# A change to a kernel

A Trainium2 kernel in Tile. Each change is traced through the code before it is run; then its result is given, and at the end why.

## The inputs

From the reference program:

~~~python
D_MODEL = 1024
BATCH = 1
SEQ = 512
DEPTH = 2
GRID_W = 64
CTX_LEN = 256
N_AB_LAYERS = (DEPTH + 1) // 2
N_C_LAYERS = DEPTH // 2
RW_HEADS = 8
RW_HEAD_DIM = 64
RW_DIM = RW_HEADS * RW_HEAD_DIM
DECAY_LORA = 64
ICLR_LORA = 64
GATE_LORA = 128
RW_COLS = 3 * RW_DIM + 2 * DECAY_LORA + 2 * ICLR_LORA + GATE_LORA
RW_SPLITS = (RW_DIM, 2 * RW_DIM, 3 * RW_DIM, 3 * RW_DIM + DECAY_LORA, 3 * RW_DIM + 2 * DECAY_LORA,
             3 * RW_DIM + 2 * DECAY_LORA + ICLR_LORA, 3 * RW_DIM + 2 * DECAY_LORA + 2 * ICLR_LORA)
LN_X_EPS = 64e-5
MLA_HEADS = 8
MLA_NOPE = 64
MLA_ROPE = 32
MLA_V = 64
MLA_QK = MLA_NOPE + MLA_ROPE
MLA_Q_RANK = 384
MLA_KV_RANK = 256
MLA_COLS = MLA_Q_RANK + MLA_KV_RANK + MLA_ROPE
AB_IN = RW_COLS + MLA_COLS
AB_OUT = RW_DIM + MLA_HEADS * MLA_V
GQA_HEADS = 16
GQA_KV_HEADS = 4
GQA_HEAD_DIM = 64
GQA_IN = (GQA_HEADS + 2 * GQA_KV_HEADS) * GQA_HEAD_DIM
N_EXPERTS = 16
N_GROUPS = 4
EXPERTS_PER_GROUP = N_EXPERTS // N_GROUPS
TOP_K = 2
~~~

The reference program's inputs, by name, type and shape:

~~~text
x: float32 [1, 512, 1024]
c: float32 [1, 1024]
ctx: float32 [1, 256, 1024]
c_ctx: float32 [1024]
ada_w: float32 [2, 1024, 6144]
ada_b: float32 [2, 6144]
norm1_g: float32 [2, 1024]
norm2_g: float32 [2, 1024]
ab_w_in: float32 [1, 1024, 2592]
ab_w_out: float32 [1, 1024, 1024]
rw_mu: float32 [1, 1920]
rw_w0: float32 [1, 2, 512]
rw_w2: float32 [1, 2, 64, 512]
rw_a0: float32 [1, 2, 512]
rw_a2: float32 [1, 2, 64, 512]
rw_k_k: float32 [1, 512]
rw_k_a: float32 [1, 512]
rw_r_k: float32 [1, 8, 64]
rw_g2: float32 [1, 128, 512]
rw_ln_w: float32 [1, 512]
rw_ln_b: float32 [1, 512]
mla_g_qa: float32 [1, 384]
mla_w_q_up: float32 [1, 384, 768]
mla_g_kva: float32 [1, 256]
mla_w_kv_up: float32 [1, 256, 1024]
mla_g_q: float32 [1, 96]
mla_g_k: float32 [1, 96]
gqa_w_in: float32 [1, 1024, 1536]
gqa_w_out: float32 [1, 1024, 1024]
gqa_g_q: float32 [1, 64]
gqa_g_k: float32 [1, 64]
router_w: float32 [1024, 16]
router_b: float32 [16]
moe_w_gate: float32 [2, 16, 1024, 256]
moe_w_up: float32 [2, 16, 1024, 256]
moe_w_down: float32 [2, 16, 256, 1024]
shared_w_gate: float32 [2, 1024, 256]
shared_w_up: float32 [2, 1024, 256]
shared_w_down: float32 [2, 256, 1024]
~~~

## The kernel

This version passes the check below. Parts that the changes do not touch are left out, as marked.

~~~python
import numpy as np
from contextlib import ExitStack, nullcontext
import concourse.bass as bass
import concourse.tile as tile
from concourse import mybir
F32=mybir.dt.float32; F32R=mybir.dt.float32r; I32=mybir.dt.int32
AF=mybir.ActivationFunctionType; ALU=mybir.AluOpType
PSUM=bass.MemoryType.PSUM; DRAM=bass.MemoryType.DRAM; SEG=[0]; CAP=1.4; PARTS=('ma', 'ga')
FI={9:(0,1),10:(3,4)}; TL=((2,),(5,))
CDEC=float(np.exp(np.float64(-0.5)))
def vw(ap, dims, off=0):
    return bass.AP(tensor=ap.tensor, offset=ap.offset+off, ap=[list(ap.ap[0])]+[list(d) for d in dims])
class Plan:
# ... lines 14 to 25 left out
        def tile(self,shape,dt,**k):
            t=self.pool.tile(shape,dt,**k)
            key=(id(self),k.get('tag') or k['name']); R=self.plan.slots.setdefault(key,[]); R.append(Plan.tid(t)); n=k.get('bufs',self.bufs)
            if len(R)>n: self.plan.prev[R[-1]]=R[-1-n]
            return t
    def __init__(self,tc,nc):
        self.tc,self.nc,self.on,self.slots,self.prev,self.pools=tc,nc,False,{},{},[]
# ... lines 33 to 36 left out
    def pool(self,p,bufs=1): self.pools.append(Plan.Pool(self,p,bufs)); return self.pools[-1]
# ... lines 38 to 48 left out
        ps,pn=x.ap[0]; ps=max(ps,1); p0=x.offset//ps; f0=x.offset%ps
# ... lines 50 to 53 left out
    def keep(self,eng,m,f,a,k):
# ... lines 55 to 62 left out
        for x,w in [(x,False) for x in ins]+[(x,True) for x in outs]:
# ... lines 64 to 67 left out
            R=self.acc.setdefault(nm,[])
# ... lines 69 to 121 left out
    def stop(self):
        self.on=False; ops=self.ops; N=len(ops)
# ... lines 124 to 138 left out
        while st:
# ... lines 140 to 151 left out
        while done<len(G):
            for e in self.ENG:
                while free[e]<=now and ready[e]:
# ... lines 155 to 163 left out
            nx=[]
            if fut: nx.append(fut[0][0])
            while wake and wake[0]<=now: heapq.heappop(wake)
            if wake: nx.append(wake[0])
            if not nx: break
            now=max(now,min(nx))
            while fut and fut[0][0]<=now:
# ... lines 171 to 182 left out
def rsqrt(nc,sp,x,n,scale,eps,name,bufs=2,e=None):
    e=e or nc.vector
    v=sp.tile([128,n],F32,name=name+"v",bufs=bufs); y=sp.tile([128,n],F32,name=name+"y",bufs=bufs); t=sp.tile([128,n],F32,name=name+"t",bufs=bufs)
    nc.vector.tensor_scalar(v,x,scale,eps,op0=ALU.mult,op1=ALU.add)
    nc.vector.tensor_scalar(y.bitcast(I32),v.bitcast(I32),1,None,op0=ALU.logical_shift_right)
    nc.vector.tensor_scalar(y.bitcast(I32),y.bitcast(I32),-1,MAGIC,op0=ALU.mult,op1=ALU.add)
    for _ in range(3):
        e.tensor_tensor(t,y,y,ALU.mult)
        if e is nc.gpsimd:
            e.tensor_tensor(t,t,v,ALU.mult); e.tensor_scalar(t,t,-0.5,1.5,op0=ALU.mult,op1=ALU.add); e.tensor_tensor(y,t,y,ALU.mult)
        else:
            e.scalar_tensor_tensor(t,t,-0.5,v,op0=ALU.mult,op1=ALU.mult); e.scalar_tensor_tensor(y,t,1.5,y,op0=ALU.add,op1=ALU.mult)
    return y
def rwkv(tc, nc, K, y, bon, sa):
    ident=K['ident']; W=6; NS=4; sp=pp=None; psum=None; last=[None]
# ... lines 198 to 200 left out
    def big(nm): return psum(nm) if pp is None else pp.tile([128,4,128],F32,tag="big",name=nm,bufs=4)
    def both(nm,tag,n): return pp.tile([128,2,4,64],F32,tag=tag,name=nm,bufs=n)
# ... lines 203 to 205 left out
    def ring(nm,sh,n):
        R=RG.setdefault(nm,[[],0]); i=R[1]%n; R[1]+=1
# ... lines 208 to 219 left out
    def prep(w,d):
        sp=sa; pre=U_.setdefault(w,[])
# ... lines 222 to 227 left out
        a=T4("a"); lora=((K['w2'],K['tw1'],K['w0h'],sg,d,big("psw")),(K['a2'],K['a1'],K['a0h'],a,1-d,big("psa")))
        for hp in range(4):
            for wt,x,_,_,g,ps in lora: nc.tensor.matmul(ps[:,hp,:],lhsT=wt[64*g:64*g+64,hp*128:(hp+1)*128],rhs=x[64*g:64*g+64,t0:t0+128],start=True,stop=True)
        for _,_,bias,o,_,ps in lora:
# ... lines 232 to 317 left out
                V.tensor_reduce(vw(Ts,[[16,n],[1,n]],o+16*n),t3,mybir.AxisListType.X,ALU.add)
            yield
        for ci in range(2):
            nc.sync.dma_start(blocks(TR[ci]),Ts[HS[ci]])
            for h,hs in enumerate(HS):
                nc.sync.dma_start(TQ[ci][hs,0:4],half(TR[ci],h,0,4)); nc.sync.dma_start(TP[ci][hs,4:8],half(TR[ci],h,4,4))
        yield
    def tmat(w,ci):
        Ad=U_[w,ci][0]; P,Q=TP[ci],TQ[ci]; f=lambda t: t.rearrange("p a b -> p (a b)")
        Aoff=sp.tile([128,2,4,2,64],F32,name="Aoff",bufs=1); ZZ=Aoff.rearrange("p d a b t -> p (d a b t)").rearrange("p (i d a t) -> p i d a t",i=2,d=2,a=4)
        for d in range(2): nc.vector.tensor_tensor(Aoff[:,d],vw(Ad[:,d],[[64,4],[0,2],[1,64]]),vw(K['moff'][d],[[0,4],[64,2],[1,64]]),ALU.mult)
        nc.vector.transpose(f(P[:,0:4]),f(Q[:,0:4])); nc.vector.transpose(f(Q[:,4:8]),f(P[:,4:8]))
        psG=bigm("psG")
        for d in range(2): mm(psG[:,d],lambda h,hp: Aoff[:,d,hp,h,:],lambda h,hp: Q[:,4*d+hp,:])
        L=Lb[0]
        for h,hs in enumerate(HS): nc.scalar.copy(L[hs,:,:,h],psG[hs])
        z=lambda d,hp: P[:,4*d+hp,:]; T=Tb[ci]; td=P.rearrange("p (d h) t -> p d h t",d=2)
        yield
        for i in range(3):
            psX=bigm("psX")
            for d in range(2): mm(psX[:,d],lambda h,hp: L[:,d,hp,h,:],lambda h,hp: z(d,hp))
            if i<2:
                Z=ZZ[:,i]; nc.vector.tensor_tensor(Z,psX,td,ALU.add); z=lambda d,hp,Z=Z: Z[:,d,hp,:]
                yield
            else:
                for h,hs in enumerate(HS): nc.vector.tensor_tensor(T[hs,:,:,h],psX[hs],td[hs],ALU.add)
        yield
    def chain(w,ci):
        _,rb,bkt=U_.pop((w,ci)); su=U_.pop((w,ci,'S')); T=Tb[ci]; pre=U_[w]
        nxs=U_.get((w+ci,1-ci,'S')); cs=[chunk(w,d,ci) for d in range(2)]
        if w+ci==0:
            for h,hs in enumerate(HS): nc.vector.memset(su[hs,:,h,0],0.0)
        psX=chm("cX")
        for d in range(2): mm(psX[:,d],lambda h,hp: pre[d][1][:,cs[d],h,hp,:],lambda h,hp: su[:,d,h,0,hp,:])
        X=sp.tile([128,2,4,64],F32,name="X",bufs=1); nc.scalar.copy(X,psX)
        yield
        psU=chm("cU")
        for d in range(2): mm(psU[:,d],lambda h,hp: T[:,d,hp,h,:],lambda h,hp: X[:,d,hp,:])
        for h,hs in enumerate(HS): nc.scalar.copy(su[hs,:,h,1],psU[hs])
        yield
        if nxs is not None:
            psS=chm("cS")
            for d in range(2):
                for hp in range(4):
                    for h,hs in enumerate(HS):
                        nc.tensor.matmul(psS[hs,d,hp,:],lhsT=bkt[:,d,hp,64*h:64*h+64],rhs=su[:,d,h,1,hp,:],start=True,stop=False,skip_group_check=True)
                        nc.tensor.matmul(psS[hs,d,hp,:],lhsT=ident[:,hs],rhs=su[:,d,h,0,hp,:],start=False,stop=True,skip_group_check=True)
            for h,hs in enumerate(HS):
                if ci==0: nc.scalar.copy(nxs[hs,:,h,0],psS[hs])
                else:
                    for d in range(2): nc.vector.tensor_tensor(nxs[hs,d,h,0],psS[hs,d],vw(U_[w+1][d][3][hs],[[1,4],[0,64]]),ALU.mult)
        psY=chm("cY")
        for h,hs in enumerate(HS):
            for i in range(8): d,hp=divmod(i,4); nc.tensor.matmul(psY[hs,d,hp,:],lhsT=su[hs,d,h,0,hp,:],rhs=pre[d][1][hs,cs[d],2,hp,:],start=i==0,stop=False,skip_group_check=True)
            for i in range(8): d,hp=divmod(i,4); hy=nc.tensor.matmul(psY[hs,d,hp,:],lhsT=su[:,d,h,1,hp,:],rhs=rb[:,d,h,hp,:],start=False,stop=True,skip_group_check=True)
        for d in range(2): addy(psY[:,d],win(w,d)*2+cs[d])
        if w+1<W: vload(w+1,ci)
        yield
    def steps(j):
        w,ci=divmod(j,2)
        u=units(w,ci)
        if ci==0:
            yield next(u); yield next(u)
            yield from prep(w,1)
            yield from u
        elif w+1<W:
            yield next(u); yield next(u)
            yield from prep(w+1,0)
            yield from u
        else: yield from u
    def rwout(w,room):
        t0=128*w; s=slice(t0,t0+128)
        yv=vw(y,[[768,4],[1,128]],t0); w4=lambda t: vw(t,[[128,4],[1,128]])
        (d,sq,v,bv),ps_,sp=room()
        g2,sel2,lnw,lnb=[K[n] for n in ('g2','sel2','lnw','lnb')]
        nc.sync.dma_start(w4(v),vw(K['vD'],[[768,4],[1,128]],t0))
        sg=sp.tile([128,128],F32,name="sgw",bufs=2); nc.sync.dma_start(sg,K['sgd'][:,s])
        ps=ps_("rm"); nc.tensor.matmul(ps,lhsT=K['bo64'],rhs=yv,start=True,stop=True)
        nc.vector.tensor_tensor(w4(d),yv,w4(ps),ALU.subtract)
        nc.scalar.activation(sq,d,AF.Square)
# ... lines 398 to 404 stand in the diff
        yield
        for q in range(4): nc.scalar.activation(d[:,128*q:128*q+128],d[:,128*q:128*q+128],AF.Identity,scale=lnw[:,q:q+1],bias=lnb[:,q:q+1])
        ps=ps_("rb")
        for q in range(4): nc.tensor.matmul(ps[:,128*q:128*q+128],lhsT=sel2[:,128*q:128*q+128],rhs=bon[:,s],start=True,stop=True)
        nc.vector.tensor_tensor(bv,ps,v,ALU.mult)
        nc.gpsimd.tensor_tensor(d,d,bv,ALU.add)
        yield
        ps=ps_("rg")
        for q in range(4): nc.tensor.matmul(ps[:,128*q:128*q+128],lhsT=g2[:,128*q:128*q+128],rhs=sg,start=True,stop=True)
        nc.vector.tensor_tensor(yv,w4(d),w4(ps),ALU.mult)
        yield
    def spare():
        A,B=[ring("BK",None,2).rearrange("p a b c d -> p (a b c d)") for _ in range(2)]
        return (A[:,0:512],A[:,512:1024],B[:,0:512],B[:,512:1024]),lambda nm: big(nm).rearrange("p a b -> p (a b)"),sp
    def outs(ws,room):
        for w in ws: yield from rwout(w,room)
    def tail(room): return merge(*[outs(ws,room) for ws in TL])
    def then(*gs):
        for g in gs: yield from g
    def thread():
        N=2*W
        vload(0,0); vload(0,1)
        yield from merge(tmat(0,0),then(prep(1,0),steps(2)))
        for j in range(N):
            g=[chain(*divmod(j,2))]
            if j+1<N: g.append(then(*([tinv(j//2+1)] if j%2 else []),tmat(*divmod(j+1,2))))
            if j+3<N: g.append(steps(j+3))
            if j in FI: g.append(outs(FI[j],spare))
            yield from merge(*g[::-1])
    def early(ps):
        nonlocal psum
        psum=ps; lm=sa.tile([128,256],F32,name="lm"); LM.append(lm); l3=lm.rearrange("p (a b) -> p a b",a=16)
        nc.gpsimd.memset(lm,1.0); nc.gpsimd.affine_select(l3,l3,[[1,16],[-1,16]],ALU.is_ge,0.0,base=0,channel_multiplier=0)
        TP.append(sa.tile([128,8,64],F32,name="TP0")); nc.gpsimd.memset(TP[0],0.0)
        for i in range(2):
            TR.append(K['dp'].tile([64,16,129],F32,name=f"tdr{i}"))
            for h,hs in enumerate(HS): nc.sync.dma_start(half(TR[i],h,0,8),TP[0][hs])
        TQ.append(sa.tile([128,8,64],F32,name="TQ0")); TP.append(sa.tile([128,8,64],F32,name="TP1")); TQ.append(sa.tile([128,8,64],F32,name="TQ1"))
        yield from then(prep(0,0),prep(0,1),units(0,0),units(0,1),tinv(0))
    def body(s,p):
        nonlocal sp,pp
        sp,pp=s,p
        for L,nm,n in ((Lb,"L",1),(Tb,"T",2)): L.extend(sp.tile([128,2,4,2,64],F32,name=f"{nm}{len(L)}") for _ in range(n))
        for t in Lb+Tb: nc.gpsimd.memset(t,0.0)
        return thread(),tail
    return early,body
def merge(*gs):
    live=[[g,1.0,0.0] if not isinstance(g,tuple) else [g[0],float(g[1]),0.0] for g in gs]
    while live:
        t=min(live,key=lambda x: x[2])
        SEG[0]+=1
        try: next(t[0]); t[2]+=1.0/t[1]
        except StopIteration: live.remove(t)
        yield
def run_all(g):
    for _ in g: pass
class Lazy(dict):
    def __missing__(self,k):
        self[k]=self.make[k](); return self[k]
def masks():
    out={}
    idx=np.arange(64); s=idx[:,None]; t=idx[None,:]
    for d in range(2):
        st=(s<t) if d==0 else (s>t); inc=(s<=t) if d==0 else (s>=t)
        off=st&((s//16)!=(t//16))
        b=np.zeros((2,64,2,64),np.float32)
        for h in range(2): b[h,:,h,:]=off
        out[f'moff{d}']=b.reshape(128,128)
        for n,m in (('mstr',st),('minc',inc)): out[f'{n}{d}']=np.concatenate([m,m],0).astype(np.float32)
    out['ident']=np.eye(128,dtype=np.float32)
    sm=np.ones((128,260),np.float32); sm[:,::65]=0; out['smask']=sm
    return out
EPS=1e-6
def pack_front(I):
    f=np.float32
    A=lambda x: np.ascontiguousarray(x,dtype=f)
    o={}
    o['xin']=A(np.concatenate([I['ctx'][0],I['x'][0]],0))
    c2=np.stack([I['c_ctx'],I['c'][0]],-1)
    cc=np.zeros((128,8,32),f); cc[:,:,:2]=c2.reshape(8,128,2).transpose(1,0,2)
    o['cT']=cc.reshape(128,256)
    o['ada_w']=A(I['ada_w'].reshape(2,8,128,3,4,2,256).transpose(0,3,2,1,5,4,6).reshape(2,3,128,8,2048))
    b=I['ada_b'].reshape(2,3,4,512); bb=np.zeros((2,3,128,512),f)
    for g in range(4):
        for c in range(2): bb[:,:,32*g+c]=b[:,:,g]
    o['ada_b']=bb
    w=I['ab_w_in'][0]; sw=lambda v,n: np.concatenate([v[...,:n],v[...,n+64:n+128],v[...,n:n+64],v[...,n+128:]],-1); w=sw(w,1664)
    o['w_rw']=A(w[:,:1920].reshape(8,128,15,128).transpose(2,1,0,3))
    o['w_mla']=A(w[:,1920:].reshape(8,128,2,336).transpose(2,1,0,3))
    fm=lambda v: np.asarray(v,f).reshape(-1,128).T
    par=[('n1g',fm(I['norm1_g'])),('n2g',fm(I['norm2_g'])),('mu',fm(sw(np.asarray(I['rw_mu'][0]),1664))),('w0',fm(I['rw_w0'][0])),('a0',fm(I['rw_a0'][0])),
         ('kk',fm(I['rw_k_k'][0])),('ka',fm(I['rw_k_a'][0])),('rk',fm(I['rw_r_k'][0])),('lnw',fm(I['rw_ln_w'][0])),('lnb',fm(I['rw_ln_b'][0])),
         ('gqa',fm(I['mla_g_qa'][0])),('gkva',fm(I['mla_g_kva'][0]))]
    off=0; PO={}
    for n,a in par: PO[n]=(off,a.shape[1]); off+=a.shape[1]
    o['par']=A(np.concatenate([a for _,a in par],1))
    o['w2']=A(I['rw_w2'][0].reshape(128,512)); o['a2']=A(I['rw_a2'][0][::-1].reshape(128,512))
    o['g2']=A(I['rw_g2'][0])
    s2=np.zeros((128,4,128),f)
    for q in range(4):
        for par in range(2): s2[32*q+par,q,par*64:par*64+64]=1
    o['sel2']=s2.reshape(128,512)
    return o
PAR=[('n1g',16),('n2g',16),('mu',15),('w0',8),('a0',8),('kk',4),('ka',4),('rk',4),('lnw',4),('lnb',4),('gqa',3),('gkva',2)]
PO={}; _o=0
for _n,_c in PAR: PO[_n]=(_o,_c); _o+=_c
NPAR=_o
def consts():
    m=masks(); cols=[]
    for n in ('ident','moff0','moff1','mstr0','mstr1','minc0','minc1','smask'): cols.append(m[n])
    bo=np.zeros((128,128),np.float32); bo[:64,:64]=1; bo[64:,64:]=1; cols.append(bo)
    hs=np.zeros((128,32),np.float32)
    for h in range(2): hs[64*h:64*h+64,h]=1
    cols.append(hs)
    return np.concatenate(cols,1)
CO={}; _o=0
for _n,_c in (('ident',128),('moff0',128),('moff1',128),('mstr0',64),('mstr1',64),('minc0',64),('minc1',64),('smask',260),('bones',128),('hsel',32)): CO[_n]=(_o,_c); _o+=_c
NCST=_o
def split(nc, hi, lo, src, e1, e2):
    e1(hi,src)
    return e2(lo,src,hi.bitcast(F32),ALU.subtract)
class Kn: pass
def setup(tc,nc,K,gp,D):
    ct=gp.tile([128,8,32],F32,name="ct"); nc.scalar.dma_start(ct.rearrange("p a b -> p (a b)"),D['cT'])
    K.sc=gp.tile([128,8,32],F32,name="sct")
    nc.scalar.activation(K.sc,ct,AF.Silu)
    cst=gp.tile([128,NCST],F32,name="cst"); nc.gpsimd.dma_start(cst,D['cst'])
    K.c={n:cst[:,o:o+c] for n,(o,c) in CO.items()}
    par=gp.tile([128,NPAR],F32,name="par"); nc.gpsimd.dma_start(par,D['par'])
    K.p={n:par[:,o:o+c] for n,(o,c) in PO.items()}
    K.ident=K.c['ident']
    K.eps=gp.tile([128,4],F32,name="epst")
    for i,v in enumerate((1e-6,1e-12,64e-5,0.0)): nc.vector.memset(K.eps[:,i:i+1],v)
    K.fm=[gp.tile([128,48,2],F32,name=f"fm{l}") for l in range(2)]
    K.ms=gp.tile([128,6,4],F32,name="ms"); K.rq=gp.tile([128,6,2],F32,name="rq")
    K.AB={}
def ada(tc,nc,K,l,groups,D,ring,pp,sp):
    for g in groups:
        ps=pp()
        for k in range(8):
            w=ring([128,2048],"adaw"); ld=nc.sync.dma_start(w,D['ada_w'][l,g,:,k,:])
            for q in range(4):
                    nc.tensor.matmul(ps[32*q:32*q+32,:],lhsT=K.sc[:,k,:],rhs=vw(w,[[1024,2],[1,256]],256*q),start=k==0,stop=k==7,skip_group_check=True,tile_position=(0,32*q))
        b=sp.tile([128,512],F32,name="adab"); nc.scalar.dma_start(b,D['ada_b'][l,g])
        r=sp.tile([128,512],F32,name="adar"); nc.vector.tensor_tensor(r,ps,b,ALU.add)
        pt=pp()
        for j in range(4): nc.tensor.transpose(pt[:,128*j:128*j+128],r[:,128*j:128*j+128],K.ident)
        nc.scalar.copy(K.fm[l][:,16*g:16*g+16,:].rearrange("p (q j) c -> p q j c",q=4),
                       vw(pt,[[32,4],[128,4],[1,2]]))
        nc.scalar.dma_start(K.rows[l,g],r)
    return ld
# ... lines 556 to 573 stand in the diff
            nc.scalar.copy(K.fm[l][:,16*g:16*g+16,:].rearrange("p (q j) c -> p q j c",q=4),
                           vw(pt,[[32,4],[128,4],[1,2]]))
            nc.sync.dma_start(K.rows[l,g],r)
def mkAB(nc,K,gp,l,which,scb,shb):
    A=gp.tile([128,8,2],F32,name=f"A{l}{which}")
    g=K.p['n1g' if which==1 else 'n2g'][:,8*l:8*l+8]
    nc.vector.tensor_scalar(A,K.fm[l][:,scb:scb+8,:],1.0,None,op0=ALU.add)
    nc.vector.tensor_tensor(A,A,vw(g,[[1,8],[0,2]]),ALU.mult)
    K.AB[l,which]=(A,K.fm[l][:,shb:shb+8,:])
def norm_T(tc,nc,K,A,B,tiles,seg,hi,lo,lf,pp):
    def tr():
        for k in range(8):
            for (c,t0,n) in seg:
                ps=pp()
                for j in range(n): nc.tensor.transpose(ps[:,128*j:128*j+128],tiles[t0+j][:,128*k:128*k+128],K.ident)
                (nc.scalar.copy if n>2 else nc.vector.tensor_copy)(lf[:,k,128*t0:128*(t0+n)],ps[:,:128*n])
    def mod():
        for k in range(8):
            for (c,t0,n) in seg:
                s=slice(128*t0,128*(t0+n))
                nc.scalar.activation(lf[:,k,s],lf[:,k,s],AF.Identity,scale=A()[:,k,c:c+1],bias=B()[:,k,c:c+1])
            split(nc,hi[:,k],lo[:,k],lf[:,k],nc.vector.tensor_copy,nc.vector.tensor_tensor)
            yield k
    return tr,mod
FB=3; LF=8; NQ=2
def front(tc,nc,K,D,rkk,vD,pm,Vd,sgd,lora,early):
    tw1,a1,w2,a2=lora
    with tc.tile_pool(reuse_waits="tile",name="fr",bufs=1) as sp, tc.tile_pool(reuse_waits="tile",name="frp",bufs=8-NQ,space=PSUM) as pp_, tc.tile_pool(reuse_waits="tile",name="frq",bufs=NQ,space=PSUM) as pq_:
        pp_,pq_=nc.pool(pp_,8-NQ),nc.pool(pq_,NQ)
        pp=lambda: pp_.tile([128,512],F32,name="ps")
        pq=lambda: pq_.tile([128,512],F32,name="psq")
        hi=sp.tile([128,8,768],F32R,name="hhi"); lo=sp.tile([128,8,768],F32R,name="hlo")
        LT=slice(256,768); CX=slice(0,256); FT=(12,13,14,4,5,6,7,0,1,2,3,8,9,10,11)
        def load3(src,v=lambda t: t):
            w=v(sw.tile([128,8,128],F32,name="w",bufs=FB)); nc.sync.dma_start(w,src)
            W=[v(sw.tile([128,8,128],F32R,name="w"+x,bufs=FB)) for x in "hl"]; split(nc,*W,w,nc.scalar.copy,nc.vector.tensor_tensor)
            return W
        def load(ft): return load3(D['w_rw'][ft])
        def wlat(half):
            return [[x[:,k] for x in W] for k0,n in ((0,3),(3,3),(6,2))
                    for W in (load3(D['w_mla'][half,:,k0:k0+n,:],lambda t: t.rearrange("p a b -> p (a b)")[:,:336*n].rearrange("p (k c) -> p k c",c=336)),) for k in range(n)]
        def inproj(W,p1,p2,ks):
            for ps,sl,n in ((p1,LT,512),(p2,CX,256)):
                for k in ks:
                    for j,(a,b) in enumerate(((W[0],hi),(W[0],lo),(W[1],hi))):
                        nc.tensor.matmul(ps[:,:n],lhsT=a[:,k,:],rhs=b[:,k,sl],start=k+j==0,stop=k==7 and j==2)
        pw=tc.tile_pool(reuse_waits="tile",name="frw",bufs=1); sw=nc.pool(pw.__enter__())
        with tc.tile_pool(reuse_waits="tile",name="frx",bufs=1) as sx:
            ring=lambda sh,nm: sx.tile(sh,F32,tag="adaw",name=nm,bufs=5)
            xT=sx.tile([128,8,768],F32,name="xT")
            xn=[sx.tile([128,1024],F32,name=f"xn{i}") for i in range(6)]
            for i in range(6): nc.sync.dma_start(xn[i],D['xin'][128*i:128*i+128,:])
            xss=sx.tile([128,6],F32,name="xss")
            for i,x in enumerate(xn):
                nc.scalar.activation(xT.rearrange("p a b -> p (a b)")[:,1024*i:1024*i+1024],x,AF.Square,accum_out=xss[:,i:i+1])
            r=rsqrt(nc,sx,xss,6,1.0/1024,EPS,"xr",1)
            for i,x in enumerate(xn):
                if i%2: nc.scalar.activation(x,x,AF.Copy,scale=r[:,i:i+1])
                else: nc.vector.tensor_scalar(x,x,r[:,i:i+1],None,op0=ALU.mult)
            tr,mod=norm_T(tc,nc,K,lambda:A,lambda:B,xn,[(1,2,4),(0,0,2)],hi,lo,xT,pp)
            tr()
            last=ada(tc,nc,K,0,[0],D,ring,pq,sx)
            mkAB(nc,K,K.gp,0,1,8,0)
            A,B=K.AB[0,1]
            with tc.issue_after(last.ins): head=[(ft,load(ft),pp(),pp()) for ft in FT[:3]]
            for k in mod():
                for _,w,p1,p2 in head: inproj(w,p1,p2,(k,))
        with tc.tile_pool(reuse_waits="tile",name="fry",bufs=1) as sy:
            mu1=sy.tile([128,15],F32,name="mu1"); nc.vector.tensor_scalar(mu1,K.p['mu'],-1.0,1.0,op0=ALU.mult,op1=ALU.add)
            kh=sy.tile([128,4],F32,name="kh"); nc.vector.tensor_scalar(kh,K.p['kk'],0.5,None,op0=ALU.mult)
            muh=sy.tile([128,15],F32,name="muh"); nc.vector.tensor_scalar(muh,K.p['mu'],0.5,None,op0=ALU.mult)
            for fi,ft in enumerate(FT):
                if fi<3: _,_,p1,p2=head[fi]
                else:
                    W=load(ft); p1=pp(); p2=pp(); inproj(W,p1,p2,range(8))
                if fi==LF:
                    for t,n in ((w2,'w2'),(a2,'a2')): nc.sync.dma_start(t,D[n])
                pb=sy.tile([128,771],F32,name="pb",bufs=2)
                nc.gpsimd.memset(vw(pb,[[257,2]]),0.0); nc.gpsimd.memset(pb[:,770:771],0.0)
                nc.scalar.copy(pb[:,258:770],p1); nc.scalar.copy(pb[:,1:257],p2[:,:256])
# ... lines 654 to 694 left out
        with tc.tile_pool(reuse_waits="tile",name="frz",bufs=1) as sy:
            sy=nc.pool(sy)
            def latent():
                for half in range(2):
                    W=WL if half==0 else wlat(1)
# ... lines 700 to 709 left out
            nc.start(); run_all(merge(latent(),early(lambda nm: pp().rearrange("p (a b) -> p a b",a=4)))); nc.stop()
            t=sy.tile([128,6,2],F32,name="mst"); nc.vector.tensor_tensor(t[:,:,0],K.ms[:,:,0],K.ms[:,:,1],ALU.add); nc.vector.tensor_scalar(t[:,:,1],K.ms[:,:,2],1.5,None,op0=ALU.mult)
            r=rsqrt(nc,sy,t.rearrange("p i c -> p (i c)"),12,1.0/384,EPS,"rqa",1)
# ... lines 713 to 798 left out
def mla(tc,nc,K,D,pm,oT,tail,mid):
    with tc.tile_pool(reuse_waits="tile",name="ml",bufs=1,side="right") as sp:
        sp=nc.pool(sp)
# ... lines 802 to 806 left out
        with tc.tile_pool(reuse_waits="tile",name="mlu",bufs=1) as su, tc.tile_pool(reuse_waits="tile",name="ro2",bufs=1,side="right") as sr, tc.tile_pool(reuse_waits="tile",name="mlp",bufs=1,space=PSUM) as pp_:
            su,sr,pp_=nc.pool(su),nc.pool(sr),nc.pool(pp_)
            pp=lambda nm,n: pp_.tile([128,512],F32,name=nm,bufs=n)
# ... lines 810 to 812 left out
            W={}
# ... lines 814 to 825 left out
            def room(): return [sr.tile([128,512],F32,name="ro"+x,bufs=2) for x in ("d","s","v","b")],lambda nm: pp("ro",1),sr
            def tiles():
              for i in range(6): yield from tile_(i)
            def tile_(i):
# ... lines 830 to 833 left out
                for j0,jn in ((0,3),(3,2)):
                    pt=pp("pt",2)
# ... lines 836 to 842 left out
                for u in range(2):
                    pq=pp("pq",3); j=0
# ... lines 845 to 850 left out
                for u in range(2):
                    pk=pp("pk",2); j=0
# ... lines 853 to 874 left out
                r8=rsqrt(nc,su,s8,16,1.0/96,EPS,"r8")
# ... lines 876 to 882 left out
        with tc.tile_pool(reuse_waits="tile",name="mla",bufs=1) as sa, tc.tile_pool(reuse_waits="tile",name="msc",bufs=2,space=PSUM) as psc, tc.tile_pool(reuse_waits="tile",name="mpt",bufs=2,space=PSUM) as ppt, tc.tile_pool(reuse_waits="tile",name="mpv",bufs=2,space=PSUM) as ppv:
# ... lines 884 to 905 left out
def outload(nc,D,wname,sw):
    def load(u):
        P=[]
        for k2 in range(4):
            w=sw.tile([128,2,512],F32,name="w",bufs=2); nc.sync.dma_start(w,D[wname][u,:,2*k2:2*k2+2])
            P.append([sw.tile([128,2,512],F32R,name="w"+y,bufs=4) for y in "hl"]); split(nc,*P[-1],w,nc.scalar.copy,nc.vector.tensor_tensor)
        return P
    return load
# ... lines 914 to 918 left out
def outproj(nc,K,load,W,oTs,l,xs,streams,sp,pq,half,after,ga):
    for u in range(2):
        if u: W=load(u)
# ... lines 922 to 962 left out
def moe_rows(nc,K,D,l,make,cs):
    g=make("n"); nc.scalar.dma_start(g,bass.AP(tensor=D['n2row'].tensor,offset=D['n2row'].offset+1024*l,ap=[[0,128],[1,1024]]))
    R={}
# ... lines 966 to 971 left out
def moe_norm(nc,K,D,l,xs,streams,AB,h2d,sc,sp,pq):
# ... lines 973 to 975 left out
        ps=pq("prk",1); id4=K.ident; cs=sorted(AB); n=len(cs)
# ... lines 977 to 988 left out
    def after(i):
# ... lines 990 to 1002 left out
        r=rsqrt(nc,sp,ss,1,1.0/1024,EPS,"rn2")
# ... lines 1004 to 1009 left out
def raw(nc,pool,src,tag="w",n=6):
    R=[]
# ... lines 1012 to 1015 left out
def moe(tc,nc,K,D,l,xs,streams,AB,sc,wr,shared,S,N,h2d,Yd,wtab,side,free,pp,done,ahead):
    T=len(xs); NF=NE+S; NB=NF+MAXO
    with ExitStack() as st:
        pool=lambda nm,**k: st.enter_context(tc.tile_pool(reuse_waits="tile",name=nm+str(l),bufs=1,**k))
        sp,sw,sx=[pool(n,side=side) for n in ("mo","mw","mx")]
# ... lines 1021 to 1029 left out
        def load(R,n=0,first=False):
            P=[]
            for j,w in enumerate(R): P.append([sw.tile([128,1024],F32R,name="w"+y,bufs=8) for y in "hl"]); split(nc,*P[-1],w,nc.scalar.copy,(nc.gpsimd if (j<n if first else j>=6-n) else nc.vector).tensor_tensor)
            return P
# ... lines 1034 to 1039 left out
        def turn(xg,plain):
            xT=[(sl if y=="l" else sx).tile([128,1024],F32 if plain else F32R,tag="xT"+y,name="xT"+y,bufs=2) for y in ("h" if plain else "hl")]
            for u in range(2):
                pt=pp("pt",3)
# ... lines 1044 to 1046 left out
        def ffn(xT,P,emit,mid=lambda: None,hold=()):
# ... lines 1048 to 1051 left out
            ps=pp("ps",2)
            for k in range(8): mul(ps,[t[:,128*k:128*k+128] for t in xT],[t[:,512*(k%2):512*(k%2)+512] for t in P[k//2]],k==0,k==7)
            with ExitStack() as st_:
# ... lines 1055 to 1058 left out
                pt=pp("pt",3)
                for f in range(2): nc.tensor.transpose(pt[:,128*f:128*f+128],g[:,128*f:128*f+128],K.ident)
                gt=[sx.tile([128,256],F32 if plain else F32R,tag="gt"+y,name="gt"+y,bufs=2) for y in ("h" if plain else "hl")]; put(gt,pt[:,:256])
                for u in range(2):
                    py=pp("py",2)
# ... lines 1064 to 1080 left out
        with tc.tile_pool(reuse_waits="tile",name=f"mr{l}",bufs=1) as sr:
            R=lambda nm,*sh: sr.tile([128,*sh],F32,name=nm)
# ... lines 1083 to 1111 left out
            prk=pp("prk",1)
# ... lines 1113 to 1153 left out
            pid=pp("prk",1)
# ... lines 1155 to 1207 left out
        def rest():
            n=nc.values_load(nrem[0:1,0:1],min_val=0,max_val=MAXO)
            with tc.For_i(0,n,1) as it:
# ... lines 1211 to 1214 left out
                for i in range(T):
                    nc.vector.tensor_scalar(id_[:,1:2],id_[:,0:1],-128.0*i,None,op0=ALU.add)
                    oh=sx.tile([128,128],F32,tag="g",name="oh",bufs=2); nc.vector.tensor_scalar(oh,C['io'],id_[:,1:2],None,op0=ALU.is_equal)
                    for u in range(2):
                        s=slice(512*u,512*u+512); po=pp("py",2); nc.tensor.matmul(po,lhsT=oh,rhs=y[:,s],start=True,stop=True)
# ... lines 1220 to 1228 left out
        def put_on(j):
            nonlocal W,P
            with tc.issue_after(seen[HP].ins) if j<2 else nullcontext(),tc.issue_after(K.evac.ins) if j<2 else nullcontext(): P=load(W,PP if j==0 else PL if j==1 else P0 if S else P1,j==0)
            W=fetch(j+1)
# ... lines 1233 to 1241 left out
        W=wr[3] if len(wr)>2 else fetch(0)
# ... lines 1243 to 1267 left out
def gpart(nc,D,wr,u):
    R=[]
    for k2 in range(4):
        R.append(wr.tile([128,2,512],F32,tag="w",name="wg",bufs=6)); nc.sync.dma_start(R[-1],D['w_g'][u,:,2*k2:2*k2+2])
    return R
def gqa(tc,nc,K,D,xs,rn,wr,W2,oT,room,mid):
    X=mybir.AxisListType.X
    with tc.tile_pool(reuse_waits="tile",name="gq",bufs=1) as sp:
        qt=sp.tile([128,4,16,64],F32,name="qt"); kt_=sp.tile([128,6,4,64],F32,name="kt"); vv=sp.tile([128,6,4,64],F32,name="vv")
        with tc.tile_pool(reuse_waits="tile",name="gu",bufs=1) as su, tc.tile_pool(reuse_waits="tile",name="gp",bufs=5,space=PSUM) as pp_:
# ... lines 1278 to 1286 left out
            def load(R,n=4):
                P=[]
                for j,w in enumerate(R):
                    P.append([su.tile([128,2,512],F32R,name="w"+y,bufs=5) for y in "hl"]); split(nc,*P[-1],w,nc.scalar.copy,(nc.vector if j<n else nc.gpsimd).tensor_tensor)
                return P
            def project(u,i,P):
                lat=i>=2; ps=pp_.tile([128,512],F32,name="ps"); j=0
# ... lines 1294 to 1312 left out
                r=rsqrt(nc,su,s8[:,:n],n,1.0/64,EPS,f"r{n}")
# ... lines 1314 to 1316 left out
            for t0 in (0,2,4):
# ... lines 1318 to 1321 left out
                for k in range(8):
# ... lines 1323 to 1327 left out
                    if t0==0 and k%2==W2K:
                        with tc.issue_after(late.ins): P.extend(load(W2[k//2:k//2+1],NV if k<4 else 0))
# ... lines 1330 to 1346 left out
            for u in (0,1):
                P=load(gpart(nc,D,wr,u))
                if u:
                    R=room(); pt=lambda: pp_.tile([128,512],F32,name="pt",bufs=3)
# ... lines 1351 to 1353 left out
        with tc.tile_pool(reuse_waits="tile",name="gat",bufs=1) as sa, tc.tile_pool(reuse_waits="tile",name="gsc",bufs=2,space=PSUM) as psc, tc.tile_pool(reuse_waits="tile",name="gpt",bufs=2,space=PSUM) as ppt, tc.tile_pool(reuse_waits="tile",name="gpv",bufs=2,space=PSUM) as ppv:
# ... lines 1355 to 1365 left out
INS=['cst','sel2','xin','cT','ada_w','ada_b','w_rw','w_mla','par','w2','a2','g2','wq','wkv','mg','w_out','ropem','ropeg','w_ex','w_sh','rw','rb','n2row','cmoe','w_g','g_out','gg']
def pack(I):
    I={k:np.asarray(v) for k,v in I.items()}
# ... lines 1369 to 1371 left out
def program(tc,D,out):
    nc=Plan(tc,tc.nc)
    with tc.tile_pool(reuse_waits="tile",name="g",bufs=1) as gp, tc.tile_pool(reuse_waits="tile",name="dr",bufs=1,space=DRAM) as dp:
# ... lines 1375 to 1385 left out
        py,gy=pool("gy"); y=gy.tile([128,4,768],F32,tag="y",name="y")
# ... lines 1387 to 1404 left out
        with tc.tile_pool(reuse_waits="tile",name="rwp",bufs=1) as sp, tc.tile_pool(reuse_waits="tile",name="rwps",bufs=1,space=PSUM) as pp:
            sp,pp=nc.pool(sp),nc.pool(pp); main,tail=body(sp,pp); nc.start()
            run_all(merge((ada_steps(nc,tc,K,[(0,1),(0,2),(1,0),(1,1),(1,2)],D,sp,pp,lambda: None),1),(main,PM)))
# ... lines 1408 to 1411 left out
        W=[]
# ... lines 1413 to 1416 left out
        mla(tc,nc,K,D,pm,oT,tail,ahead0); pw,load,W=W[0][0],W[1],W[2]
# ... lines 1418 to 1426 left out
        with tc.tile_pool(reuse_waits="tile",name="op",bufs=1) as sp:
# ... lines 1428 to 1435 left out
            outproj(nc,K,load,W,[[t[:,k%4] for t in (oT if k>3 else mixT)] for k in MIXK],0,xs,st,sp,pq,lambda: yr[:,next(it)%4],moe_norm(nc,K,D,0,xs,st,mo,h2d[0],sc,nm,pq),ga)
# ... lines 1437 to 1439 left out
        def done(i,t,p):
            nc.scalar.activation(t,xs[i],AF.Square,accum_out=ssn[:,i:i+1])
            if i%2: nc.gpsimd.tensor_copy(rn[:,i-1:i+1],rsqrt(nc,p,ssn[:,i-1:i+1],2,1.0/1024,EPS,"rnn",e=nc.gpsimd))
# ... lines 1443 to 1445 left out
        def late():
            close(pr); p5,g5=pool("g5","right"); pw,gw=pool("ow1","right"); load=outload(nc,D,'g_out',nc.pool(gw))
            oT=[g5.tile([128,8,512],F32R,name="o1"+x) for x in "hl"]; o1.extend((p5,pw,oT,load)); return oT
        gqa(tc,nc,K,D,xs,rn,gr,WG,late,lambda: [gx.tile([128,1024],F32R,tag=t,name="f"+t) for t in ("x0","x1","mG0")],lambda: o1.append(o1[3](0)))
        p5,pw,oT,load,W=o1
        pr,gr=pool("wr1"); pr2,gr2=pool("mq1"); pt1,tg=pool("gt1"); ga=gates(nc,K,1,[1],tg); mo=moe_rows(nc,K,D,1,lambda n: gx.tile([128,1024],F32,tag={"n":"x0","A1":"mG0","B1":"x1","G1":"mG1"}[n],name="l"+n),(1,)); sc=gr.tile([128,4,4,4],F32,name="sc1")
        pn,nm=pool("nm1"); np1,npp1=pool("nmp1",space=PSUM); pq=lambda n,b: npp1.tile([128,512],F32,name=n,bufs=b)
        with tc.tile_pool(reuse_waits="tile",name="og",bufs=1) as sp:
            SR=shared(1)(gr); W0=first_load(nc,D,1,gr2)
            outproj(nc,K,load,W,[[t[:,k] for t in oT] for k in range(8)],1,xs[2:],[1]*4,sp,pq,lambda: sp.tile([128,512],F32,name="t",bufs=2),moe_norm(nc,K,D,1,xs[2:],[1]*4,mo,h2d[1],sc,nm,pq),ga)
# ... lines 1456 to 1464 left out
    D={k:nc.dram_tensor("in_"+k,v.shape,mybir.dt.from_np(v.dtype),kind="ExternalInput").ap() for k,v in arr.items()}
# ... lines 1466 to 1470 left out
~~~

## The check

Each version is built for the chip and then run in the instruction-level simulator with its race detector on. The run must end, and the outputs must be finite and agree with the reference within bounds. A version can fail by a data race, a semaphore race, a deadlock, NaN or inf, wrong values, a read of memory that it has not written, or a refusal by the build. The simulator fills memory that was never written with NaN and refuses most reads of bytes that still belong to an earlier tile. Tile gives a tile its slot at its first write; tiles of one tag take their slots in the order in which the code first writes them, while other ready work may be reordered; a deadlock over slots is found when the kernel is built. The race detector takes semaphore waits and drains, with what follows from them, as order. Queue order serves between TensorE's matmuls and transposes, except in the row-tile case below; on another engine it does not order a compute instruction's write after an earlier compute instruction's read, whatever the distance. It also counts as data races, when nothing orders them, two engines on one PSUM bank and 32-partition quadrant, reads included; two matmuls from different row tiles of one tiling mode into one bank and quadrant; and two Pool instructions in which different Q7 cores both read or both write the same 16 partitions, the cores being counted from each operand's start partition. A wait on an engine's compute instruction covers its earlier compute instructions. Most reads of SBUF or PSUM bytes last written under another tensor's name are refused, padding included.

## Change 1, to the kernel above

~~~diff
--- before.py
+++ after.py
@@ -398,7 +398,7 @@
         yield
         ps=ps_("rv")
         for q in range(4): nc.tensor.matmul(ps[32*q:32*q+32,0:128],lhsT=K['hs64'],rhs=sq[:,128*q:128*q+128],start=True,stop=True,skip_group_check=True,tile_position=(0,32*q))
-        r=rsqrt(nc,sp,ps[:,0:128],128,1.0,64e-5,"ror",2)
+        r=rsqrt(nc,sp,ps[:,0:128],128,1.0,64e-5,"ror",1)
         ps=ps_("rr")
         for q in range(4): nc.tensor.matmul(ps[:,128*q:128*q+128],lhsT=sel2[:,128*q:128*q+128],rhs=r,start=True,stop=True)
         nc.vector.tensor_tensor(d,d,ps,ALU.mult)
@@ -556,18 +556,19 @@
 def ada_steps(nc,tc,K,lgs,D,sp,pp,last):
     todo=[(l,g,k,h) for l,g in lgs for k in range(8) for h in range(2)]
     def load(l,g,k,h):
-        w=sp.tile([128,1024],F32,name="adaw",bufs=2); nc.gpsimd.dma_start(w,D['ada_w'][l,g,:,k,1024*h:1024*h+1024]); return w
-    q=[load(*x) for x in todo[:2]]
+        w=sp.tile([128,1024],F32,name="adaw",bufs=3); nc.gpsimd.dma_start(w,D['ada_w'][l,g,:,k,1024*h:1024*h+1024]); return w
+    q=[load(*x) for x in todo[:3]]; nx=3
     for i,(l,g,k,h) in enumerate(todo):
         if k+h==0:
-            ps=pp.tile([128,512],F32,name="psa",bufs=1); r=sp.tile([128,512],F32,name="adar"); nc.sync.dma_start(r,D['ada_b'][l,g])
+            ps=pp.tile([128,512],F32,name="psa",bufs=1)
         w=q.pop(0)
         with tc.issue_after(last()) if last() is not None else nullcontext():
             for c in range(4):
                 nc.tensor.matmul(ps[32*c:32*c+32,256*h:256*h+256],lhsT=K.sc[:,k,:],rhs=w[:,256*c:256*c+256],start=k+h==0,stop=k==7,skip_group_check=True,tile_position=(0,32*c))
-        if i+2<len(todo): q.append(load(*todo[i+2]))
+        while nx<min(len(todo),i+4-(i>14 and i%16 in (15,0,1))): q.append(load(*todo[nx])); nx+=1
         yield
         if k+h==8:
+            r=sp.tile([128,1024],F32,tag="adaw",name="adar",bufs=3)[:,0:512]; nc.sync.dma_start(r,D['ada_b'][l,g])
             nc.vector.tensor_tensor(r,ps,r,ALU.add)
             pt=pp.tile([128,512],F32,tag="psa",name="pta",bufs=1)
             for j in range(4): nc.tensor.transpose(pt[:,128*j:128*j+128],r[:,128*j:128*j+128],K.ident)
~~~

### Trace

1. Hunk by hunk.
- `rwout`: the `ror` rsqrt gets bufs 1, was 2. Tags `rorv`, `rory`, `rort`, 512 B per partition each.
- `ada_steps` `load`: tag `adaw`, [128,1024] F32, bufs 3, was 2.
- Prefetch: three tiles up front, with a counter `nx`.
- Group start: only `psa` is allocated there; the `adar` tile and its bias DMA leave.
- Loop tail: a `while nx<min(...)` replaces the single refill.
- Group end: `r` becomes the first 512 columns of a [128,1024] tile under tag `adaw`, filled on the sync queue.

2. `ror` with one buffer. `rsqrt` writes v, y, t, and y is last read by the four `rr` matmuls. Could the next call need its slot while the old y is still wanted? No `yield` stands between the rsqrt call and `rhs=r`. In `tail`, where `TL` merges w=2 and w=5, one generator finishes rv, ror and rr before the other enters that step. The second call's v waits for the first call's last v reader, and its y for the `rr` matmuls. Neither waits on anything later. The PSUM tiles `rv` and `rr` are taken in the same order. This costs overlap only.

3. Slots for the first trips. `todo` has 5*8*2=80 entries. Before the loop, tiles 0,1,2 are loaded and nx=3. At i=0 the guard `i>14` is false, so the bound is 4: tile 3 loads after tile 0's matmuls are issued and takes the slot of tile 0. At i=1 tile 4 takes that of tile 1. At i=14 the bound is 18, so tile 17 loads over tile 14. Live tiles are 15,16,17.

4. Group boundary. At i=15 (k=7,h=1) the bound is 15+4-1=18 and nx=18, so nothing loads. After the yield, k+h==8 holds and `adar` is the next `adaw` tile. Three back in the tag is tile 15, whose matmuls are already issued. i=16: bound 19, tile 18 follows tile 16. i=17: bound 20, tile 19 follows tile 17. i=18: bound 22, tiles 20 and 21 load: 20 takes the slot of `adar`, 21 that of 18. All readers of `adar` (add, four transposes, `K.rows` DMA) stand in the block at i=15. No tile is requested before its predecessor's last reader is written.

5. Middle and last trips. i=31,32,33 have i%16 of 15,0,1 and repeat step 4 with nx=34,35,36; i=34 brings two. At i=76 the bound is min(80,80), so tile 79 loads. At i=79 nothing is left and `adar` follows tile 79 after its matmuls. `q.pop(0)` always finds tile i: at i=18 `q` holds 18 and 19. The count closes.

6. Can the Plan reordering put tile 18's gpsimd DMA before `adar`'s sync DMA and use up the slots? Tile 18 needs tile 16 released. Tile 16's matmuls write a fresh `psa` with bufs=1, behind `pta`, whose transposes read `adar`. So tile 16 cannot be consumed before `adar` has been filled and read. `adar` needs only tile 15, whose matmuls depend on nothing of `adar`. No cycle appears. The body of `stop` is left out, but these are data and slot dependencies visible in printed lines.

7. Bias data. The sync DMA writes [128,512] of `r` from `D['ada_b'][l,g]` before `tensor_tensor(r,ps,r,ALU.add)`. One operand is PSUM, the other SBUF, which VectorE permits. Transposes and the row DMA read only columns 0:511, all written under this tile's name. Columns 512:1023 are never read through `r`; the next `adaw` tile rewrites all 1024.

8. Cross-queue reuse. The Trainium skill's DMA page gives no order between DMAs without a completion semaphore. The slot moves from gpsimd load to PE, to sync DMA, and back to a gpsimd load after the row DMA. Every transfer is a tile release or a dependency inside one tile, for which Tile emits waits, the outgoing DMA included.

9. PSUM groups. The matmuls, their `start=k+h==0` and tile positions are unchanged. `ps` now stays one DMA longer before the add, and `pta` still follows it.

10. Tag naming. Does a tile with only `name="adaw"` share with `tag="adaw"`? The Plan key is `k.get('tag') or k['name']`, and both say bufs=3. Even if the underlying pool split them, only space would change.

11. Space in `rwp`: adaw +4096 B, adar -2048 B, ror -3*512 B, a net +512 B per partition. The `sr` pool of `mla` shrinks by 1536 B. The full total cannot be formed from the printed lines; growth is small.

12. Weighing. The riskiest new access is `adar` written over tile 15's slot, with tile 20 written over it. The guard `i%16 in (15,0,1)` and the `psa` chain close it. What remains is the unseen 512 B of room. The forecast is a pass.

Verdict before the run: it passes the check (chance of passing: 86 in 100).

### Result

The version passed the check. It also gave the right result on a Trainium2 chip.

## Why change 1 passed

A near version deadlocked:

~~~text
DeadlockException: Deadlock detected!
Tile yr_8962 (needed by I-8963, InstDMACopy from kernel.py::21) is waiting for a slot of tag 'y' of pool 'gy' (bufs=1); all of that tag's slots are held by y_92.
Tile adar_2376 (needed by I-3396, InstDMACopy from kernel.py::180) is waiting for a slot of tag 'adaw' of pool 'rwp' (bufs=3); all of that tag's slots are held by adaw_2368, adaw_2369, adaw_2373.
If the tiles on a line above must be live at the same time, raise bufs= for their tag or give some of them another tag.
  line 1468, in kernel: with tile.TileContext(nc,schedule_with_timeline_sim=True) as tc:
~~~

From that version to this one:

~~~diff
--- before.py
+++ after.py
@@ -558,5 +558,5 @@
     def load(l,g,k,h):
         w=sp.tile([128,1024],F32,name="adaw",bufs=3); nc.gpsimd.dma_start(w,D['ada_w'][l,g,:,k,1024*h:1024*h+1024]); return w
-    q=[load(*x) for x in todo[:3]]
+    q=[load(*x) for x in todo[:3]]; nx=3
     for i,(l,g,k,h) in enumerate(todo):
         if k+h==0:
@@ -566,5 +566,5 @@
             for c in range(4):
                 nc.tensor.matmul(ps[32*c:32*c+32,256*h:256*h+256],lhsT=K.sc[:,k,:],rhs=w[:,256*c:256*c+256],start=k+h==0,stop=k==7,skip_group_check=True,tile_position=(0,32*c))
-        if i+3<len(todo): q.append(load(*todo[i+3]))
+        while nx<min(len(todo),i+4-(i>14 and i%16 in (15,0,1))): q.append(load(*todo[nx])); nx+=1
         yield
         if k+h==8:
~~~

Three slots of `adaw` serve both the weight halves and `adar`, so the weak place is the end of a group. In the near version `if i+3<len(todo): q.append(load(*todo[i+3]))` loads tile 18 at i=15. The tag's order is then 15,16,17,18,`adar`, so `adar` needs the slot of tile 16. Tile 16 is released only by its matmuls, which write the next `psa`. That tag has bufs=1 and stands behind `pta`, whose transposes read `adar`: a cycle.

The message names it: `adar_2376` waits while `adaw_2368`, `adaw_2369` and `adaw_2373` hold all three slots, very likely tiles 16, 17 and 18. The `yr_8962` line is likely only later work stuck behind it.

Here `while nx<min(len(todo),i+4-(i>14 and i%16 in (15,0,1)))` has bound 18 at i=15 with nx already 18. Nothing loads, and `adar` follows 15,16,17. It takes the slot of tile 15, whose matmuls wait on nothing from `adar`. Tiles 18 and 19 come at i=16 and i=17; i=18 brings 20, over `adar`, and 21. The deciding rule, first writes of one tag taken in code order, comes from the check's description of Tile; the cycle comes from the code.

The trace in hindsight. The forecast was right. Step 4 decided it: at i=15 nothing loads, so the tile three back from `adar` is 15. Step 6 adds the chain `adar`, `pta`, `psa`, tile 16, the very chain that closes into a cycle in the near version. Step 12 credits the `psa` chain jointly with the guard; it is the guard that keeps `adar` off tile 16's slot, since the chain stands in the near version too. Steps 6 and 11 rested partly on left-out lines, the body of `stop` and the space total of `rwp`; the pass settles both for this build, including the net 512 B. The chip run gave the right result as well.

To carry over. When a tile of another use joins a prefetched tag, list the tag's first writes in code order at the boundary and check that the tile whose slot it takes can be released without the new tile's own result, here through the single-buffered `psa`.
